# A change to a kernel

A Trainium2 kernel in Tile. Each change is traced through the code before it is run; then its result is given, and at the end why.

## The inputs

From the reference program:

~~~python
D_MODEL = 2048
BATCH = 1
SEQ = 512
DEPTH = 1
GMLP_WIDTH = 1024
GMLP_GROUPS = 8
GMLP_GROUP_DIM = GMLP_WIDTH // GMLP_GROUPS
CHUNK = 128
ATTN_HEADS = 8
HEAD_DIM = 128
ATTN_WIDTH = ATTN_HEADS * HEAD_DIM
Q_LORA_RANK = 512
IDX_HEADS = 16
IDX_HEAD_DIM = 64
IDX_ROPE_DIM = 32
INDEX_TOPK = 256
QUERY_BLOCK = 128
ROPE_THETA = 10000.0
FFN_HIDDEN = -(-8 * D_MODEL // (3 * 256)) * 256
N_MOD = 6
NORM_EPS = 1e-6
COL_UV = 0
COL_QLAT = COL_UV + 2 * GMLP_WIDTH
COL_K = COL_QLAT + Q_LORA_RANK
COL_V = COL_K + ATTN_WIDTH
COL_KIDX = COL_V + ATTN_WIDTH
COL_IDXW = COL_KIDX + IDX_HEAD_DIM
COL_GATE = COL_IDXW + IDX_HEADS
IN_COLS = COL_GATE + 2 * D_MODEL
kernel_name = "hybrid_gmlp_dsa_gated_block"
_drawn_inputs = setup_inputs
def setup_inputs(seed: int = 0) -> dict:
    key = jax.random.key(seed)
    ks = iter(jax.random.split(key, 32))
    f32 = jnp.float32
    def nrm(shape, scale):
        return jax.random.normal(next(ks), shape, f32) * scale
    def gain(shape):
        return 1.0 + 0.1 * jax.random.normal(next(ks), shape, f32)
    L = DEPTH
    return {
        "x": nrm((BATCH, SEQ, D_MODEL), 1.0),
        "c": nrm((BATCH, D_MODEL), 1.0),
        "w_mod": nrm((L, D_MODEL, N_MOD * D_MODEL), 0.5 * D_MODEL ** -0.5),
        "b_mod": nrm((L, N_MOD * D_MODEL), 0.01),
        "g_pre_mix": gain((L, D_MODEL)),
        "g_post_mix": gain((L, D_MODEL)),
        "w_in": nrm((L, D_MODEL, IN_COLS), D_MODEL ** -0.5),
        "gmlp_ln_g": gain((L, GMLP_WIDTH)),
        "gmlp_ln_b": nrm((L, GMLP_WIDTH), 0.02),
        "gmlp_w_s": nrm((L, GMLP_GROUPS, CHUNK, CHUNK), CHUNK ** -0.5),
        "gmlp_b_s": gain((L, GMLP_GROUPS, CHUNK)),
        "q_lat_norm_g": gain((L, Q_LORA_RANK)),
        "w_q_up": nrm((L, Q_LORA_RANK, ATTN_WIDTH), Q_LORA_RANK ** -0.5),
        "w_qidx_up": nrm((L, Q_LORA_RANK, IDX_HEADS * IDX_HEAD_DIM), Q_LORA_RANK ** -0.5),
        "kidx_ln_g": gain((L, IDX_HEAD_DIM)),
        "kidx_ln_b": nrm((L, IDX_HEAD_DIM), 0.02),
        "w_proj_a": nrm((L, GMLP_WIDTH, D_MODEL), GMLP_WIDTH ** -0.5),
        "w_proj_b": nrm((L, ATTN_WIDTH, D_MODEL), ATTN_WIDTH ** -0.5),
        "w_out": nrm((L, D_MODEL, D_MODEL), D_MODEL ** -0.5),
        "g_pre_ffn": gain((L, D_MODEL)),
        "g_post_ffn": gain((L, D_MODEL)),
        "w_ffn_gate": nrm((L, D_MODEL, FFN_HIDDEN), D_MODEL ** -0.5),
        "w_ffn_up": nrm((L, D_MODEL, FFN_HIDDEN), D_MODEL ** -0.5),
        "w_ffn_down": nrm((L, FFN_HIDDEN, D_MODEL), FFN_HIDDEN ** -0.5),
    }
def setup_inputs(seed=0):
    import zlib
    import numpy as np
    out = dict(_drawn_inputs(seed))
    spreads = {}
    factors = {'b_mod': 3.15,
     'gmlp_ln_b': 21.95,
     'q_lat_norm_g': 2.831,
     'kidx_ln_g': 3.442,
     'kidx_ln_b': 8.0,
     'gmlp_ln_g': 2.705}
    for name, (base, spread) in spreads.items():
        noise = np.random.default_rng([zlib.crc32(name.encode()), seed]).standard_normal(out[name].shape)
        drawn = base * np.exp(spread * noise) if base else spread * noise
        out[name] = __import__('jax').numpy.asarray(drawn.astype(out[name].dtype))
    for name, factor in factors.items():
        out[name] = (out[name] * factor).astype(out[name].dtype)
    return out
~~~

## The kernel

This version passes the check below. Parts that the changes do not touch are left out, as marked.

~~~python
from contextlib import ExitStack
import numpy as np
import concourse.bass as bass
import concourse.tile as tile
from concourse import mybir
from concourse.masks import make_identity
F32 = mybir.dt.float32
F32R = mybir.dt.float32r
I32 = mybir.dt.int32
AF = mybir.ActivationFunctionType
ALU = mybir.AluOpType
AX = mybir.AxisListType
P = 128
S = 512
D = 2048
KD = D // P
FF = 5632
KF = FF // P
H = 8
HI = 16
HT = 256
EPS = 1e-6
FILL = -3.3e38
MARK = -3.4028e38
NEG = -1e30
DMA_AHEAD = 4
SPLIT_AHEAD = 2
FILL_UNITS = 5
KA = 5
PREP_RATE = 0.6
MODS_M = 20
LAST = 3
EV_SLACK = 0.0
PE_SLACK = 0.3
V_GPM, V_GOM, V_GPF, V_GOF, V_QG, V_LG, V_LB, N_VEC = 0, 16, 32, 48, 64, 68, 76, 84
class Side:
    def __init__(self, name, gen):
        self.name, self.gen, self.hold, self.ready, self.done = name, gen, 0, 0.0, False
        self.kind, self.arg = "ev", 0.0
        self.advance()
    def advance(self):
        try:
            self.kind, self.arg = next(self.gen)
        except StopIteration:
            self.done = True
class Step:
    def __init__(self, src, mm, n=1024, dur=5.2, post=None, pre=None, cost=0.0):
        self.src, self.mm, self.n, self.dur, self.post, self.pre, self.cost = src, mm, n, dur, post, pre, cost
def build(tc, a, out):
    nc = tc.nc
    with ExitStack() as ctx:
        ctx.enter_context(tc.manual_schedule())
        body(ctx, tc, nc, a, out)
def body(ctx, tc, nc, a, out):
    PSUM = bass.MemoryType.PSUM
    sy, gq = nc.sync, nc.gpsimd
    def tt(o, x, y, op):
        nc.vector.tensor_tensor(out=o, in0=x, in1=y, op=op)
    def ts(o, x, s1, op0, s2=None, op1=None):
        kw = {} if op1 is None else {"op1": op1}
        nc.vector.tensor_scalar(out=o, in0=x, scalar1=s1, scalar2=s2, op0=op0, **kw)
    def stt(o, x, s, y, op0, op1, **kw):
        nc.vector.scalar_tensor_tensor(out=o, in0=x, scalar=s, in1=y, op0=op0, op1=op1, **kw)
    def act(o, x, f, **kw):
        nc.scalar.activation(o, x, f, **kw)
    def f32(t):
        return t.bitcast(F32)
    def split(src, h, l):
        nc.scalar.copy(h, src)
        tt(l, src, f32(h), ALU.subtract)
    def pool(name, side="left", **kw):
        return tc.alloc_tile_pool(name=name, bufs=1, side=side, **kw)
    const = ctx.enter_context(tc.tile_pool(name="const", bufs=1))
    wp = ctx.enter_context(tc.tile_pool(name="wp", bufs=1))
    pp = ctx.enter_context(tc.tile_pool(name="pp", bufs=1, space=PSUM))
    drp = ctx.enter_context(tc.tile_pool(name="drp", bufs=1, space=bass.MemoryType.DRAM))
    def ps_mm(name="ps"):
        return pp.tile([P, 512], F32, name=name, tag="mm", bufs=4)
    def ps_aux(name="pa"):
        return pp.tile([P, 512], F32, name=name, tag="aux", bufs=4)
    def banks(name):
        return [ps_mm(name) if i < 4 else ps_aux(name) for i in range(8)]
    plan = []
# ... lines 84 to 86 left out
    def start(name, gen):
        side.append(Side(name, gen))
        side[-1].ready = max(now["ve"], now["pe"]) + 1.0
        side.sort(key=lambda s: s.name in ("mods", "index"))
# ... lines 91 to 106 left out
    def fetch(i):
        raw = wp.tile([P, 1024], F32, name="wraw", tag="wraw", bufs=3)
        sy.dma_start(raw[:, :plan[i].n], plan[i].src)
        loaded[i] = raw
    def load(i):
        pump()
        if not stream and i < len(plan) and i not in loaded:
            fetch(i)
    stream, used = [], {"row": 0}
    def pump():
        while stream:
            what, i = stream[0]
            if what == "w":
                if i >= 3 and i - 3 not in parts:
                    return
                fetch(i)
            else:
                if len(mods.raw) >= used["row"] + 3:
                    return
                mods.load(i)
            stream.pop(0)
    def divide(i):
        if i < len(plan) and i not in parts:
            while i not in loaded:
                load(i)
            st, raw = plan[i], loaded[i]
            h = wp.tile([P, 1024], F32R, name="wh", tag="wh", bufs=3)
            l = wp.tile([P, 1024], F32R, name="wl", tag="wl", bufs=3)
            split(raw[:, :st.n], h[:, :st.n], l[:, :st.n])
            parts[i] = (h, l)
    def ahead():
        return DMA_AHEAD if prepared["n"] == KD else DMA_AHEAD - 1
    def run():
        post, pcost = None, 0.0
        for i, st in enumerate(plan):
            if post:
                post()
# ... lines 144 to 173 left out
        if post:
            post()
    def mm3(ps, wh, wl, xh, xl, first, last):
        nc.tensor.matmul(ps, wl, xh, start=first, stop=False)
        nc.tensor.matmul(ps, wh, xh, start=False, stop=False)
        nc.tensor.matmul(ps, wh, xl, start=False, stop=last)
    def nat3(ps, xh, xl, wh, wl, first, last):
        nc.tensor.matmul(ps, xl, wh, start=first, stop=False)
        nc.tensor.matmul(ps, xh, wh, start=False, stop=False)
        nc.tensor.matmul(ps, xh, wl, start=False, stop=last)
    ident = const.tile([P, P], F32, name="ident")
    make_identity(nc, ident)
    ones = const.tile([P, P], F32, name="ones")
    nc.vector.memset(ones, 1.0)
    eps = const.tile([P, 1], F32, name="eps")
    nc.vector.memset(eps, EPS)
    vec = const.tile([P, N_VEC], F32, name="vec")
    bmod = const.tile([P, 96], F32, name="bmod")
    macc = const.tile([P, 2, 96], F32, name="macc")
    mod = const.tile([P, 96], F32, name="mod")
    gsm = const.tile([P, KD], F32, name="gsm")
    gsf = const.tile([P, KD], F32, name="gsf")
    gg = const.tile([P, 32], F32, name="gg")
    q_d = drp.tile([H, P, S], F32, name="q_d")
    k_d = drp.tile([H, P, S], F32, name="k_d")
    kn_d = drp.tile([8, P, 512], F32, name="kn_d")
    v_d = drp.tile([H, P, 4, P], F32, name="v_d")
    qi_d = drp.tile([3, 4, P, 512], F32R, name="qi_d")
    x1_d = drp.tile([4, P, D], F32, name="x1_d")
    gg_d = drp.tile([32, P], F32, name="gg_d")
    xpool = pool("xpool")
    Xh = xpool.tile([P, 2, KD, HT], F32R, name="Xh")
    Xl = xpool.tile([P, 2, KD, HT], F32R, name="Xl")
    def two(t):
        return t.rearrange("p (a t) -> p a t", a=2)
    def xm(t, k):
        return t[:, :, k, :]
    def xs(t, k, tok):
        return t[:, tok // 2, k, (tok % 2) * P:(tok % 2) * P + P]
    def rstd_cols(acc, nt):
        pc = ps_aux("pc")
        for t in range(nt):
            nc.tensor.matmul(pc[:, t:t + 1], acc[:, t * P:(t + 1) * P], ones[:, 0:1], start=True, stop=True)
        return pc
    def rstd_of(pc, nt, n, pl):
        r = pl.tile([P, 4], F32, name="rs", tag="rs", bufs=1)
        act(r[:, :nt], pc[:, :nt], AF.Sqrt, bias=eps[:, 0:1], scale=1.0 / n)
        nc.vector.reciprocal(out=r[:, :nt], in_=r[:, :nt])
        return r
    def row_of(r, nt):
        pb = ps_aux("pb")
        for t in range(nt):
            nc.tensor.matmul(pb[:, t * P:(t + 1) * P], r[:, t:t + 1].to_broadcast([P, P]), ident, start=True, stop=True)
        return pb
    def rstd_row(acc, nt, n, pl):
        return row_of(rstd_of(rstd_cols(acc, nt), nt, n, pl), nt)
    class Mods:
        def __init__(self, name, side_, queue, bufs):
            self.pool, self.queue, self.bufs = pool(name, side_), queue, bufs
            self.cb = self.pool.tile([P, D], F32, name="cb")
            self.raw = {}
        def load(self, i):
            self.raw[i] = []
            for hf in range(2):
                w = self.pool.tile([P, 1024], F32, name="modw", tag="modw", bufs=self.bufs)
                self.queue.dma_start(w, a["w_mod"][i, :, hf * 1024:(hf + 1) * 1024])
                self.raw[i].append(w)
        def half(self, i, hf):
            w = self.raw[i][hf]
            stt(w, w, 1.0, self.cb[:, hf * 1024:(hf + 1) * 1024], ALU.mult, ALU.mult, accum_out=macc[:, hf, i:i + 1])
        def end(self, i):
            stt(mod[:, i:i + 1], macc[:, 0, i:i + 1], macc[:, 1, i:i + 1], bmod[:, i:i + 1], ALU.add, ALU.add)
        def gen(self, rows, cost=2.0):
            rows = list(rows)
            if rows:
                self.load(rows[0])
            for n, i in enumerate(rows):
                for hf in range(2):
                    yield "ev", cost
                    self.half(i, hf)
                self.end(i)
                if n + 1 < len(rows):
                    self.load(rows[n + 1])
    gp = pool("gp", "right")
    vg = gp.tile([P, 4, 1024], F32, name="vg")
    u = gp.tile([P, 8, S], F32, name="u")
    mods = Mods("mp", "left", sy, 6)
    stp = pool("stp")
    xt = [stp.tile([P, 4, S], F32, name=f"xt{g}") for g in range(4)]
    rx = stp.tile([P, S], F32, name="rx")
    def xk(k):
        return xt[k // 4][:, k % 4, :]
    def row(i):
        mods.half(i, 0)
        mods.half(i, 1)
        mods.end(i)
        used["row"] += 1
        pump()
    def begin():
        crow = vg[0:1, 0:2, :].rearrange("p a n -> p (a n)")
        sy.dma_start(crow, a["c"].rearrange("(o n) -> o n", o=1))
        for g in range(4):
            sy.dma_start(xt[g], a["xt"][g])
            if g == 1:
                sy.dma_start(bmod, a["b_mod"])
                sy.dma_start(vec, a["vec"])
        stream.extend([("r", 16), ("r", 0), ("w", 0)])
        n, f, i = 1, 0.0, 1
        while n < KD:
            f += 1.0 if i < KA else PREP_RATE
            while f >= 1.0 and n < KD:
                stream.extend([("r", 16 + n), ("r", n)])
                n, f = n + 1, f - 1.0
            stream.append(("w", i))
            i += 1
        pump()
        pcs = []
        for i in range(4):
            pcs.append(ps_mm("pc"))
            nc.tensor.matmul(pcs[i], ones[0:1, :], crow[:, i * 512:(i + 1) * 512], start=True, stop=True)
        sums = [u[:, 4, :], u[:, 5, :]]
        for k in range(KD):
            if k in (6, 10):
                for i in range(2):
                    i += (k - 6) // 2
                    nc.scalar.copy(mods.cb[:, i * 512:(i + 1) * 512], pcs[i])
            sq = sums[k] if k < 2 else stp.tile([P, S], F32, name="sq", tag="sq", bufs=3)
            act(sq, xk(k), AF.Square)
            if k >= 2:
                tt(sums[k % 2], sums[k % 2], sq, ALU.add)
        tt(sums[0], sums[0], sums[1], ALU.add)
        pc = rstd_cols(sums[0], 4)
        row(16)
        r = rstd_of(pc, 4, D, stp)
        row(0)
        pb = row_of(r, 4)
        tt(xk(0), xk(0), pb, ALU.mult)
        nc.scalar.copy(rx, pb)
    def prep(k):
        if k:
            row(k)
        stt(gsm[:, k:k + 1], mod[:, 16 + k:17 + k], 1.0, vec[:, V_GPM + k:V_GPM + k + 1], ALU.add, ALU.mult)
        act(xk(k), xk(k), AF.Identity, bias=mod[:, k:k + 1], scale=gsm[:, k:k + 1])
        nc.scalar.copy(xm(Xh, k), two(xk(k)))
        if k and k + 1 < KD:
            mods.half(17 + k, 0)
        tt(xm(Xl, k), two(xk(k)), f32(xm(Xh, k)), ALU.subtract)
        if k == 0:
            divide(0)
            mods.half(17 + k, 0)
        if k + 1 < KD:
            mods.half(17 + k, 1)
            mods.end(17 + k)
            used["row"] += 1
            pump()
            tt(xk(k + 1), xk(k + 1), rx, ALU.mult)
    cur = {}
    def natural8(w, key, ks, first, last, post=None, pre=None):
        for k in ks:
            def mm(h, l, k=k):
                if k == first:
                    cur[key] = banks(key)
                for c in range(2):
                    for t in range(4):
                        nat3(cur[key][c * 4 + t], xs(Xh, k, t), xs(Xl, k, t), h[:, c * 512:(c + 1) * 512],
                             l[:, c * 512:(c + 1) * 512], k == first, k == last)
            plan.append(Step(a[w][k], mm, post=post if k == last else None,
                             pre=(lambda k=k: pre(k)) if pre else None))
    def feats8(w, key, ks, first, last, post=None, pre=None):
        for k in ks:
            def mm(h, l, k=k):
                if k == first:
                    cur[key] = banks(key)
                for m in range(8):
                    mm3(two(cur[key][m]), h[:, m * P:(m + 1) * P], l[:, m * P:(m + 1) * P], xm(Xh, k), xm(Xl, k),
                        k == first, k == last)
            plan.append(Step(a[w][k], mm, post=post if k == last else None,
                             pre=(lambda k=k: pre(k)) if pre else None))
    def natural4(src, key, nk, lhs, toks, done, pre=None):
        for kk in range(nk // 2):
            def mm(h, l, kk=kk):
                if kk == 0:
                    cur[key] = {t: ps_mm(key) for t in toks}
                for j in range(2):
                    k = 2 * kk + j
                    for t in toks:
                        xh, xl = lhs(k, t)
                        nat3(cur[key][t], xh, xl, h[:, j * 512:(j + 1) * 512], l[:, j * 512:(j + 1) * 512],
                             k == 0, k == nk - 1)
# ... lines 363 to 365 left out
    def ftile(src, ng, xh, xl, bank, done, m=P, n=S, pre=None):
        key = {}
        for g in range(ng):
            def mm(h, l, g=g):
                if g == 0:
                    key["ps"] = bank()
                o = two(key["ps"][:m]) if n == S else key["ps"][:m, :n]
                for j in range(8):
                    k = g * 8 + j
                    mm3(o, h[:, j * m:(j + 1) * m], l[:, j * m:(j + 1) * m], xh(k), xl(k), k == 0, k == ng * 8 - 1)
            plan.append(Step(src(g), mm, n=8 * m, dur=5.2 * n / S, pre=pre if g == 0 else None,
                             post=(lambda: done(key["ps"])) if g == ng - 1 else None))
    def hx(k):
        return xm(Xh, k)
    def lx(k):
        return xm(Xl, k)
    def xlhs(k, t):
        return xs(Xh, k, t), xs(Xl, k, t)
    def prep_by(n):
        while prepared["n"] < min(n, KD):
            prep(prepared["n"])
            prepared["n"] += 1
            if prepared["n"] == KD:
                start("mods", mods.gen(range(32, 32 + MODS_M)))
    def prep_rate(k, n):
        prepared["f"] += n
        while prepared["f"] >= 1.0:
            prepared["f"] -= 1.0
            prep_by(prepared["n"] + 1)
        prep_by(k + 2)
    def gv_half():
        for i in range(8):
            nc.scalar.copy(vg[:, i % 4, (i // 4) * 512:(i // 4) * 512 + 512], cur["gps"][i])
    def u_half():
        for i in range(8):
            nc.scalar.copy(u[:, i, :], cur["ups"][i])
    gw = {}
    def rope(pl, dst, src, heads, half, c, s):
        x1, x2 = src[:, :, 0:half], src[:, :, half:2 * half]
        tm = [pl.tile([P, 256], F32, name=f"rt{i}", tag=f"rt{i}", bufs=1) for i in range(4)]
        t1, t2, t3, t4 = [t[:, :heads * half].rearrange("p (h d) -> p h d", d=half) for t in tm]
        tt(t1, x2, s, ALU.mult)
        tt(t3, x1, c, ALU.mult)
        tt(t2, x1, s, ALU.mult)
        tt(t4, x2, c, ALU.mult)
        tt(dst[:, :, 0:half], t3, t1, ALU.subtract)
        tt(dst[:, :, half:2 * half], t4, t2, ALU.add)
    def tables(pl, *names):
        t = {}
        for n in names:
            t[n] = pl.tile([P, 4, 64 if n[3] == "q" else 16], F32, name=n)
            gq.dma_start(t[n], a[n])
        return t
    def rope_q(pl, tab, dst, src, t):
        rope(pl, dst.rearrange("p (h d) -> p h d", d=P), src.rearrange("p (h d) -> p h d", d=P), 4, 64,
             tab["cosq"][:, t:t + 1, :].to_broadcast([P, 4, 64]), tab["sinq"][:, t:t + 1, :].to_broadcast([P, 4, 64]))
    kx = {}
    def k_out():
# ... lines 424 to 427 left out
        for i in range(8):
            e.append(p.tile([P, 512], F32, name=f"kx{i}"))
# ... lines 430 to 433 left out
        def chain():
            for i in range(8):
                yield "ev", 2.2
                rope_q(p, tab, e[i], e[i], i % 4)
                gq.dma_start(kn_d[i], e[i])
        start("krope", chain())
        g = gw["p"] = pool("gw", "right")
        gw["bs"] = g.tile([P, 8, P], F32, name="bs")
        gw["ws"] = g.tile([P, 8, P], F32, name="ws")
        gw["trw"] = g.tile([P, P], F32, name="trw")
# ... lines 444 to 449 left out
    def gv_end():
# ... lines 451 to 454 left out
        def ln():
            yield "ev", 2.0
            mk = g.tile([P, P], I32, name="mk")
            zero = g.tile([P, P], F32, name="zero")
# ... lines 459 to 462 left out
            mv = g.tile([P, 4, 2], F32, name="gmv")
            for t in range(4):
                act(vg[:, t, :], vg[:, t, :], AF.Gelu_apprx_tanh)
                yield "ev", 1.4
                st = g.tile([P, 2, 6], F32, name="gst", tag="gst", bufs=2)
# ... lines 468 to 470 left out
            sd = g.tile([P, 4], F32, name="gsd")
            rs = g.tile([P, 4], F32, name="grs")
# ... lines 473 to 480 left out
    def u_end():
# ... lines 482 to 485 left out
        ya["h"] = ya["p"].tile([P, 8, S], F32R, name="ya_h")
        ya["l"] = ya["p"].tile([P, 8, S], F32R, name="ya_l")
# ... lines 488 to 490 left out
        def sv():
            act(u[:, 0, :], u[:, 0, :], AF.Gelu_apprx_tanh)
            for w in range(8):
# ... lines 494 to 503 left out
                t0 = g.tile([P, P], F32, name="t0", tag="t0", bufs=1)
                stt(t0, rw[:, :P], vec[:, V_LB + w:V_LB + w + 1], bs[:, w, :], ALU.mult, ALU.add)
                t1 = g.tile([P, 4, P], F32, name="t1", tag="t1", bufs=1)
# ... lines 507 to 515 left out
    def ql_start():
        ql["g0"] = pool("gap0")
        ql["mg"] = [ql["g0"].tile([P, S], F32, name=f"mg{j}") for j in range(3)]
        p = ql["p"] = pool("qlp")
        ql["h"] = p.tile([P, 4, S], F32R, name="qlh")
        ql["l"] = p.tile([P, 4, S], F32R, name="qll")
        tp = ql["tp"] = pool("qtp", "right")
        ql["ac"] = tp.tile([P, S], F32, name="qac")
        ql["raw"] = ql["mg"][:3] + [tp.tile([P, S], F32, name="qraw")]
    def ql_done(m):
        def done(ps):
            raw = ql["raw"][m]
            nc.scalar.copy(raw, ps)
            if m == 0:
                act(ql["ac"], raw, AF.Square)
            else:
                sq = ql["tp"].tile([P, S], F32, name="qsq", tag="qsq", bufs=1)
                act(sq, raw, AF.Square)
                tt(ql["ac"], ql["ac"], sq, ALU.add)
            if m == 3:
                start("qln", qln())
# ... lines 537 to 553 left out
    M = {}
    def m_start():
# ... lines 556 to 559 left out
        M["bias"] = [b.tile([P, P * (i + 1)], F32, name=f"bias{i}") for i in range(4)]
        kk = M["kkp"] = pool("kkp", "right")
        M["tri"] = kk.tile([P, P], F32, name="tri")
        M["idxw"] = kk.tile([P, 4, HI], F32, name="idxw")
        M["kk_h"] = kk.tile([P, S], F32R, name="kk_h")
        M["kk_l"] = kk.tile([P, S], F32R, name="kk_l")
        M["kip"] = pool("kip", "right")
        p = M["p"] = pool("kvp")
        for n in ("kidx_ln_g", "kidx_ln_b"):
            M[n] = p.tile([P, 64], F32, name=n)
# ... lines 570 to 572 left out
    def to_heads(dst_d, c, t, ps):
        o = M["p"].tile([P, 512], F32, name="kT", tag="kT", bufs=2)
        nc.scalar.copy(o, ps)
        gq.dma_start(dst_d[c * 4:(c + 1) * 4, :, t * P:(t + 1) * P].rearrange("h p t -> p h t"),
                     o.rearrange("p (h t) -> p h t", t=P))
    def ki_done(ps):
        kiT = ql["tp"].tile([P, S], F32, name="kiT", tag="qsq", bufs=1)[:80]
        nc.scalar.copy(kiT, ps[:80])
        def chain():
            while any(s.name in ("sv", "qln") and not s.done for s in side):
                yield "wait", 0.0
            yield "pe", 1
# ... lines 585 to 589 left out
            start("kt", kt_chain())
            yield "next", 0.0
            yield "ev", 3.5
            kv = kin.rearrange("p (t d) -> p t d", d=P)
            ts(M["idxw"], kv[:, :, 64:80], float(HI ** -0.5 * 64 ** -0.5), ALU.mult)
            mv = p.tile([P, 4, 2], F32, name="kmv")
            for t in range(4):
                st = p.tile([P, 6], F32, name="kst", tag="kst", bufs=2)
                nc.vector.bn_stats(out=st, in_=kv[:, t, 0:64])
                nc.vector.bn_aggr(out=mv[:, t, :], in_=st)
            sd = p.tile([P, 4], F32, name="ksd")
            rs = p.tile([P, 4], F32, name="krs")
            act(sd, mv[:, :, 1], AF.Sqrt, bias=eps[:, 0:1], scale=1.0)
            kn = M["kip"].tile([P, 4, 64], F32, name="kn")
            for t in range(4):
                ts(kn[:, t, :], kv[:, t, 0:64], mv[:, t, 0:1], ALU.subtract)
            nc.vector.reciprocal(out=rs, in_=sd)
            for t in range(4):
                stt(kn[:, t, :], kn[:, t, :], rs[:, t:t + 1], M["kidx_ln_g"], ALU.mult, ALU.mult)
            tt(kn, kn, M["kidx_ln_b"][:, None, :].to_broadcast([P, 4, 64]), ALU.add)
            yield "ev", 4.0
            rope(p, kn, kn, 4, 16, M["cosi"], M["sini"])
            h = M["kip"].tile([P, 4, 64], F32R, name="knh")
            nc.scalar.copy(h, kn)
            two_ = [M["kip"].tile([P, 4, 2, 64], F32, name=f"ks{i}") for i in range(2)]
            for i in range(2):
                nc.scalar.copy(two_[0][:, :, i, :], f32(h))
            tt(two_[1][:, :, 0, :], kn, f32(h), ALU.subtract)
            nc.vector.tensor_copy(two_[1][:, :, 1, :], two_[1][:, :, 0, :])
            yield "pe", 2
            pt = [ps_aux("kt") for _ in range(2)]
# ... lines 621 to 628 left out
        def kt_chain():
            x, p = {}, M["p"]
            def fetch(i):
                if i < 8:
                    x[i] = p.tile([P, 512], F32, name="kn", tag="kn", bufs=2)
                    gq.dma_start(x[i], kn_d[i])
            fetch(0)
            yield "next", 0.0
            yield "next", 0.0
            for i in range(8):
                fetch(i + 1)
                yield "next", 0.0
                yield "pe", 1
                pt = ps_aux("kt")
                for hh in range(4):
                    nc.tensor.transpose(pt[:, hh * P:(hh + 1) * P], x[i][:, hh * P:(hh + 1) * P], ident)
                yield "ev", 0.1
                to_heads(k_d, i // 4, i % 4, pt)
        start("ki", chain())
    ftile(lambda g: a["w_ki"][g], 2, hx, lx, ps_aux, ki_done, m=80)
    def evac(ps):
        if "p" not in M:
            drain("ki")
        out_ = {}
        for n, t in enumerate(ps):
            out_[t] = M["p"].tile([P, 512], F32, name="kev", tag="kev", bufs=4)
            nc.scalar.copy(out_[t], ps[t])
        return out_
    def rope_heads(dst_d, c, last=False):
        def done(ps):
# ... lines 659 to 661 left out
            def chain():
                for t0 in range(0, 4, 2):
                    rs = []
                    for t in range(t0, t0 + 2):
                        yield "ev", 2.2
                        x = p.tile([P, 512], F32, name="krope", tag="krope", bufs=3)
# ... lines 668 to 681 left out
    def v_done(c):
        def done(ps):
            for t, e in evac(ps).items():
                gq.dma_start(v_d[c * 4:(c + 1) * 4, :, t, :].rearrange("h p d -> p h d"),
                             e.rearrange("p (h d) -> p h d", d=P))
        return done
    def qi_done(c):
        def done(ps):
# ... lines 690 to 692 left out
            def chain():
                for t in ps:
# ... lines 695 to 699 left out
                    for g in range(2):
                        q = p.tile([P, 512], F32R, name="qs", tag="krope", bufs=3)
# ... lines 702 to 712 left out
                    for g in range(2):
                        o = p.tile([P, 512], F32R, name="qiT", tag="kT", bufs=2)
# ... lines 715 to 721 left out
    def qlhs(k, t):
        return ql["h"][:, k, t * P:(t + 1) * P], ql["l"][:, k, t * P:(t + 1) * P]
    def index():
        def me():
            return [s for s in side if s.name == "index"][0]
        while "ki" not in M:
            yield "wait", 0.0
        bias, tri = M["bias"], M["tri"]
        ix = M["ixp"] = pool("ixp", "right")
        nc.vector.tensor_copy(bias[0], tri)
        low = ix.tile([P, P], F32, name="low")
        ts(low, tri, FILL / NEG, ALU.mult)
        m8 = ix.tile([P, 4, 8], F32, name="m8")
        todo = [(i, c * 2 + g) for c in range(2) for i in (3, 2, 1) for g in range(2)]
        gran = {}
        def fetch(n):
            if n < len(todo) and n not in gran and f"qi{todo[n][1] // 2}" in M:
                i, g = todo[n]
                gran[n] = ix.tile([P, 512], F32R, name="qT", tag="qT", bufs=2)
                gq.dma_start(gran[n], qi_d[i - 1, g])
        for c in range(2):
# ... lines 743 to 747 left out
            for n, i in enumerate((3, 2, 1)):
                w, acc = P * (i + 1), bias[i]
                h = 0
                while h < 8:
# ... lines 752 to 763 left out
                    for q in pl:
                        rl = ix.tile([P, S], F32, name="rl", tag="rl", bufs=3)
# ... lines 766 to 783 left out
    def chunk(w, c, nk, lhs, toks, done, pre=None):
        natural4(lambda kk: a[w][c, kk], f"{w}{c}", nk, lhs, toks, done, pre)
    G = {}
    def g_start():
# ... lines 788 to 793 left out
        ql["mg"] += [G["gap"].tile([P, S], F32, name=f"mg{j}") for j in range(3, 14)]
        G["ybp"] = pool("ybp")
        G["yb"] = G["ybp"].tile([P, 8, S], F32, name="yb")
# ... lines 797 to 804 left out
        ql["mg"] += [g2.tile([P, S], F32, name=f"mg{j}") for j in range(14, KD)]
# ... lines 806 to 808 left out
    def attention():
        at = G["atp"] = pool("atp", "right")
        bias = M["bias"]
        units = [(h, pr) for h in range(H) for pr in ((0, 3), (1, 2))]
        hd, soft, trans, yps = {}, {}, {}, {}
        def fetch(h):
            if h < H:
                t = [at.tile([P, S], F32, name=n, tag=n, bufs=2) for n in ("qh", "kh", "vh")]
                gq.dma_start(t[0], q_d[h])
                gq.dma_start(t[1], k_d[h])
                gq.dma_start(t[2].rearrange("p (t d) -> p t d", d=P), v_d[h])
                hd[h] = t
        def parts_(pr):
            return [(pr[0], 0), (pr[1], P * (pr[0] + 1))]
        def values(n):
            h, pr = units[n]
            if pr[0] == 0:
                yps[h] = ps_mm("yp")
            pT, vh = trans.pop(n), hd[h][2]
            for i, o in parts_(pr):
                for w in range(i + 1):
                    nc.tensor.matmul(yps[h][:, i * P:(i + 1) * P], vh[:, w * P:(w + 1) * P],
                                     pT[:, o + w * P:o + (w + 1) * P], start=(w == 0), stop=(w == i))
# ... lines 832 to 834 left out
        for s in range(len(units) + 2):
# ... lines 836 to 857 left out
            if s < len(units):
                pr = units[s][1]
                sc = soft[s] = at.tile([P, 640], F32, name="sc", tag="sc", bufs=2)
                mx = at.tile([P, 2], F32, name="mx", tag="mx", bufs=2)
                sm = at.tile([P, 2], F32, name="sm", tag="sm", bufs=2)
# ... lines 863 to 871 left out
            if 1 <= s <= len(units):
                n = s - 1
                pT = trans[n] = at.tile([P, 640], F32, name="pT", tag="pT", bufs=2)
# ... lines 875 to 881 left out
    def gate(w, j, dst, pre=None):
        ftile(lambda g: a[w][j, g], 2, hx, lx, ps_mm, lambda ps: act(dst(), ps, AF.Tanh, scale=0.5), pre=pre)
    def project(w, j, dst, pre=None):
        def done(ps):
            stt(dst(), dst(), 1.0, ps, ALU.add, ALU.mult)
            if w == "w_proj_b":
                tt(ql["mg"][j], ql["mg"][j], dst(), ALU.add)
                merged(j)
        ftile(lambda g: a[w][j], 1, lambda k: two(ya["h"][:, k, :]), lambda k: two(ya["l"][:, k, :]), ps_mm, done,
              pre=pre)
    def gated_a(j):
        gate("w_ga", j, lambda j=j: ql["mg"][j])
        project("w_proj_a", j, lambda j=j: ql["mg"][j])
    gated_a(0)
    chunk("w_qi", 0, 4, qlhs, range(1, 4), qi_done(0))
# ... lines 897 to 902 left out
    for j in range(2, KD):
        gated_a(j)
    gb = {}
    def gb_of(j):
        def tile_():
            if j not in gb:
                gb[j] = G["gbp"].tile([P, S], F32, name="gb", tag="gb", bufs=4)
            return gb[j]
        return tile_
    def b_start():
        drain("after")
        for h in range(H):
            split(G["yb"][:, h, :], ya["h"][:, h, :], ya["l"][:, h, :])
        G["ybp"].release()
        G["gbp"] = pool("gbp")
    def merged(j):
        if j == KD - 4:
            start("merge", merge_all())
        elif j > KD - 4:
            split(two(ql["mg"][j]), xm(Xh, j), xm(Xl, j))
    def merge_all():
        for j in range(KD - 3):
            yield "ev", 0.7
            split(two(ql["mg"][j]), xm(Xh, j), xm(Xl, j))
    first = True
    for j in list(range(KD - 3, KD)) + list(range(KD - 3)):
        gate("w_gb", j, gb_of(j), pre=b_start if first else None)
        first = False
        if j < KD - 3:
            project("w_proj_b", j, gb_of(j))
    for j in range(KD - 3, KD):
        project("w_proj_b", j, gb_of(j))
    O = {}
    def o_start():
        drain("merge", "mods")
        G["mods"].pool.release()
        G["g2"].release()
        G["gbp"].release()
        G["gap"].release()
        ql["g0"].release()
        ya["p"].release()
        O["p"] = p = pool("op")
        O["fp"] = [pool("fp0", "right")]
        stt(gg[:, 0:16], mod[:, 32:48], 0.5, vec[:, V_GOM:V_GOM + 16], ALU.mult, ALU.mult)
        tt(gg[:, 16:32], mod[:, 80:96], vec[:, V_GOF:V_GOF + 16], ALU.mult)
        stt(gsf, mod[:, 64:80], 1.0, vec[:, V_GPF:V_GPF + 16], ALU.add, ALU.mult)
        O["row"] = p.tile([P, D], F32, name="ggrow")
        def rows():
            yield "pe", 1
            pg = ps_aux("pg")
            nc.tensor.transpose(pg[:32, :P], gg, ident)
            yield "ev", 0.1
            e = p.tile([32, P], F32, name="gge")
            nc.scalar.copy(e, pg[:32, :P])
            gq.dma_start(gg_d, e)
            gq.dma_start(O["row"], gg_d[0:16].rearrange("a b -> (a b)").partition_broadcast(P))
        start("rows", rows())
    def mix_start(hf):
        p = O["p"]
        O["mix", hf] = p.tile([P, 2, D], F32, name="mix", tag="mix", bufs=2)
        O["ssq", hf] = p.tile([P, 2, 4], F32, name="ssq", tag="ssq", bufs=2)
    def x_load(hf, i):
        if i == 0:
            drain("mix")
            O["x", hf] = O["p"].tile([P, 2, D], F32, name="xn", tag="xn", bufs=1)
        t, c = i // 4, (i % 4) * 512
        gq.dma_start(O["x", hf][:, t, c:c + 512], a["x"][hf * 2 + t, :, c:c + 512])
    def mix_done(hf, g):
        mix, ssq = O["mix", hf], O["ssq", hf]
        for t in range(2):
            for c in range(2):
                ps, o = O["ps"][t, c], g * 1024 + c * 512
                junk = O["p"].tile([P, 512], F32, name="junk", tag="junk", bufs=2)
                act(junk, ps, AF.Square, scale=0.5, accum_out=ssq[:, t, g * 2 + c:g * 2 + c + 1])
                tt(mix[:, t, o:o + 512], ps, O["row"][:, o:o + 512], ALU.mult)
        if g == 1:
            start("mix", mix_chain(hf))
    def sum_of(ssq, p):
        s = p.tile([P, 1], F32, name="rc", tag="rc", bufs=4)
        nc.vector.reduce_sum(out=s, in_=ssq, axis=AX.X)
        return s
    def root(s):
        act(s, s, AF.Sqrt, bias=eps[:, 0:1], scale=1.0 / D)
    def inv(s):
        nc.vector.reciprocal(out=s, in_=s)
    def mix_chain(hf):
        p, mix, ssq, xn = O["p"], O["mix", hf], O["ssq", hf], O["x", hf]
        ss2 = p.tile([P, 2, 2], F32, name="ss2", tag="ss2", bufs=2)
        def part(x, t, c):
            return x[:, t, c * 1024:(c + 1) * 1024]
        def add(t, c):
            stt(part(mix, t, c), part(mix, t, c), r[t], part(xn, t, c), ALU.mult, ALU.add)
        def square(t, c):
            junk = p.tile([P, 1024], F32, name="junk2", tag="junk2", bufs=1)
            act(junk, part(mix, t, c), AF.Square, accum_out=ss2[:, t, c:c + 1])
            gq.dma_start(x1_d[hf * 2 + t][:, c * 1024:(c + 1) * 1024], part(mix, t, c))
        def norm(t):
            for c in range(2):
                act(part(xn, t, c), part(mix, t, c), AF.Copy, scale=r2[t][:, 0:1])
# ... lines 1002 to 1034 left out
        for kk in range(0, KD, 4):
# ... lines 1036 to 1041 left out
            for j in range(4):
                yield "ev", 0.4
                k = kk + j
                h2 = p.tile([P, HT], F32, name="h2", tag="h2", bufs=2)
                act(h2, pt[j // 2][:, (j % 2) * HT:(j % 2) * HT + HT], AF.Identity, bias=mod[:, 48 + k:49 + k],
                    scale=gsf[:, k:k + 1])
                nc.scalar.copy(Xh[:, hf, k, :], h2)
                tt(Xl[:, hf, k, :], h2, f32(Xh[:, hf, k, :]), ALU.subtract)
    for hf in range(2):
        for g in range(2):
            for k in range(KD):
                def mm(h, l, hf=hf, g=g, k=k):
                    if k == 0:
                        O["ps"] = {(t, c): ps_mm("po") for t in range(2) for c in range(2)}
                    for t in range(2):
                        for c in range(2):
                            nat3(O["ps"][t, c], xs(Xh, k, hf * 2 + t), xs(Xl, k, hf * 2 + t),
                                 h[:, c * 512:(c + 1) * 512], l[:, c * 512:(c + 1) * 512], k == 0, k == KD - 1)
                def pre(hf=hf, g=g, k=k):
                    if hf == 0 and g == 0 and k == 0:
                        o_start()
                    if g == 0 and k == 8:
                        mix_start(hf)
                    if g == 1 and k < 8:
                        x_load(hf, k)
                plan.append(Step(a["w_out"][g, k], mm, dur=2.6, pre=pre,
                                 post=(lambda hf=hf, g=g: mix_done(hf, g)) if k == KD - 1 else None))
    hid = {}
    def hid_of(j):
        if j not in hid:
            hid[j] = O["fp"][-1].tile([P, S], F32, name=f"hid{j}")
        return hid[j]
    def unit(j, hf, pre=None):
        n, o = (S, 0) if hf is None else (HT, hf * HT)
        sg = {}
        def gate_done(ps):
            sg[0] = O["fp"][0].tile([P, S], F32, name="sg", tag="sg", bufs=2)
            act(sg[0][:, :n], ps[:, :n], AF.Silu)
        def up_done(ps):
            tt(hid_of(j)[:, o:o + n], sg[0][:, :n], ps[:, :n], ALU.mult)
        xh = hx if hf is None else lambda k: Xh[:, hf, k, :]
        xl = lx if hf is None else lambda k: Xl[:, hf, k, :]
        ftile(lambda g: a["w_ffn_gate"][j, g], 2, xh, xl, ps_mm, gate_done, n=n, pre=pre)
        ftile(lambda g: a["w_ffn_up"][j, g], 2, xh, xl, ps_mm, up_done, n=n)
    def f_start():
        drain("mix")
        O["p"].release()
        O["fp"].append(pool("fp1", "right"))
    for j in range(FILL_UNITS):
        unit(j, 0)
    for j in range(FILL_UNITS):
        unit(j, 1, f_start if j == 0 else None)
    for j in range(FILL_UNITS, KF):
        unit(j, None)
    E = {}
    def d_start():
        xpool.release()
        p = E["p"] = pool("dp")
        E["row"] = p.tile([P, D], F32, name="frow")
        gq.dma_start(E["row"], gg_d[16:32].rearrange("a b -> (a b)").partition_broadcast(P))
        E["f"] = p.tile([P, 4, 1024], F32, name="fo")
        E["x1"] = p.tile([P, 4, D], F32, name="x1")
        E["ssq"] = p.tile([P, 4, 4], F32, name="fssq")
    def d_split(k):
        hh = E["p"].tile([P, S], F32R, name="hh", tag="hh", bufs=3)
        hl = E["p"].tile([P, S], F32R, name="hl", tag="hl", bufs=3)
        split(hid[k], hh, hl)
        E[k] = hh, hl
    def f_of(t, g, c):
        return E["f"][:, t, c * 512:(c + 1) * 512] if g == 0 else hid[t * 2 + c]
    def d_evac(t, g):
        for c in range(2):
            ps = E["ps"][t, c]
            o = g * 1024 + c * 512
            junk = E["p"].tile([P, 512], F32, name="junk", tag="junk", bufs=2)
            act(junk, ps, AF.Square, accum_out=E["ssq"][:, t, g * 2 + c:g * 2 + c + 1])
            tt(f_of(t, g, c), ps, E["row"][:, o:o + 512], ALU.mult)
    def d_mm(t, k, h, l):
        hh, hl = E[k]
        for c in range(2):
            nat3(E["ps"][t, c], hh[:, t * P:(t + 1) * P], hl[:, t * P:(t + 1) * P], h[:, c * 512:(c + 1) * 512],
                 l[:, c * 512:(c + 1) * 512], k == 0, k == KF - 1)
    def d_end(t):
        d_evac(t, 1)
        r = sum_of(E["ssq"][:, t, :], E["p"])
        root(r)
        inv(r)
        f, o = E["f"][:, t, :], out[t]
        stt(f, f, r, E["x1"][:, t, :1024], ALU.mult, ALU.add)
        sy.dma_start(o[:, :1024], f)
        for c in range(2):
            f, n = f_of(t, 1, c), 1024 + c * 512
            stt(f, f, r, E["x1"][:, t, n:n + 512], ALU.mult, ALU.add)
            sy.dma_start(o[:, n:n + 512], f)
    for g in range(2):
        for k in range(KF):
            def mm(h, l, g=g, k=k):
                if k == 0:
                    b = banks("dn")
                    E["ps"] = {(t, c): b[t * 2 + c] for t in range(4) for c in range(2)}
                if g == 0 or k < KF - LAST:
                    for t in range(4):
                        d_mm(t, k, h, l)
                    return
                E["w", k] = h, l
                for t in range(4 if k == KF - 1 else 0):
                    for kk in range(KF - LAST, KF):
                        d_mm(t, kk, *E["w", kk])
                    d_end(t)
            def pre(g=g, k=k):
                if g == 0 and k == 0:
                    d_start()
                    d_split(0)
                    d_split(1)
                if k + 2 < KF:
                    d_split(k + 2)
                elif g == 0:
                    d_split(k + 2 - KF)
                if g == 1 and k == 4:
                    for t in range(4):
                        gq.dma_start(E["x1"][:, t, :], x1_d[t])
            def post(g=g):
                for t in range(4):
                    d_evac(t, 0)
            plan.append(Step(a["w_ffn_down"][g, k], mm, pre=pre, post=post if g == 0 and k == KF - 1 else None))
    begin()
    prep_by(1)
    run()
    E["p"].release()
    O["fp"][1].release()
    O["fp"][0].release()
def _rope(seq, dim):
    inv = (np.float32(1.0) / (np.float32(10000.0) ** (np.arange(0, dim, 2, dtype=np.float32) / np.float32(dim))))
    ang = np.arange(seq, dtype=np.float32)[:, None] * inv.astype(np.float32)[None, :]
    return np.cos(ang), np.sin(ang)
def _tiles(w, g=8, m=P):
    K, M = w.shape
    return w.reshape(K // (P * g), g, P, M // m, m).transpose(3, 0, 2, 1, 4).reshape(M // m, K // (P * g), P, g * m)
def _col(v, n):
    return np.asarray(v).reshape(n, P).T
# ... lines 1182 to 1221 left out
def program(shapes):
    import concourse.bacc as bacc
    nc = bacc.Bacc("TRN2", target_bir_lowering=False, num_devices=1)
    aps = {n: nc.dram_tensor(f"in_{n}_dram", s, F32, kind="ExternalInput").ap() for n, s in shapes.items()}
    out = nc.dram_tensor("out_0_dram", (4, P, D), F32, kind="ExternalOutput").ap()
    with tile.TileContext(nc) as tc:
        build(tc, aps, out)
    return nc
def kernel(**inputs):
    from concourse.bass_utils import run_bass_kernel_spmd
    arrays = layout(inputs)
    nc = program({n: v.shape for n, v in arrays.items()})
    r = run_bass_kernel_spmd(nc, [{f"in_{n}_dram": v for n, v in arrays.items()}], core_ids=[0])
    got = np.asarray(r.results[0]["out_0_dram"])
    return np.ascontiguousarray(got.reshape(1, S, D))
~~~

## The check

Each version is built for the chip and then run in the instruction-level simulator with its race detector on. The run must end, and the outputs must be finite and agree with the reference within bounds. A version can fail by a data race, a semaphore race, a deadlock, NaN or inf, wrong values, a read of memory that it has not written, or a refusal by the build. The simulator fills memory that was never written with NaN and refuses most reads of bytes that still belong to an earlier tile. Tile gives a tile its slot at its first write; tiles of one tag take their slots in the order in which the code first writes them, while other ready work may be reordered; a deadlock over slots is found when the kernel is built.

## Change 1, to the kernel above

~~~diff
--- before.py
+++ after.py
@@ -29,7 +29,7 @@
 KA = 5
 PREP_RATE = 0.6
 MODS_M = 20
-LAST = 3
+LAST = 5
 EV_SLACK = 0.0
 PE_SLACK = 0.3
 V_GPM, V_GOM, V_GPF, V_GOF, V_QG, V_LG, V_LB, N_VEC = 0, 16, 32, 48, 64, 68, 76, 84
@@ -130,8 +130,9 @@
             while i not in loaded:
                 load(i)
             st, raw = plan[i], loaded[i]
-            h = wp.tile([P, 1024], F32R, name="wh", tag="wh", bufs=3)
-            l = wp.tile([P, 1024], F32R, name="wl", tag="wl", bufs=3)
+            p, n = (wp, 3) if i < len(plan) - LAST + 3 else (E["p"], LAST - 3)
+            h = p.tile([P, 1024], F32R, name="wh", tag="wh", bufs=n)
+            l = p.tile([P, 1024], F32R, name="wl", tag="wl", bufs=n)
             split(raw[:, :st.n], h[:, :st.n], l[:, :st.n])
             parts[i] = (h, l)
     def ahead():
@@ -327,7 +328,7 @@
             used["row"] += 1
             pump()
             tt(xk(k + 1), xk(k + 1), rx, ALU.mult)
-    cur = {}
+    cur, E = {}, {}
     def natural8(w, key, ks, first, last, post=None, pre=None):
         for k in ks:
             def mm(h, l, k=k):
@@ -589,7 +590,7 @@
             p = M["p"]
             start("kt", kt_chain())
             yield "next", 0.0
-            yield "ev", 3.5
+            yield "ev", 2.2
             kv = kin.rearrange("p (t d) -> p t d", d=P)
             ts(M["idxw"], kv[:, :, 64:80], float(HI ** -0.5 * 64 ** -0.5), ALU.mult)
             mv = p.tile([P, 4, 2], F32, name="kmv")
@@ -603,12 +604,14 @@
             kn = M["kip"].tile([P, 4, 64], F32, name="kn")
             for t in range(4):
                 ts(kn[:, t, :], kv[:, t, 0:64], mv[:, t, 0:1], ALU.subtract)
+            yield "next", 1.4
             nc.vector.reciprocal(out=rs, in_=sd)
             for t in range(4):
                 stt(kn[:, t, :], kn[:, t, :], rs[:, t:t + 1], M["kidx_ln_g"], ALU.mult, ALU.mult)
             tt(kn, kn, M["kidx_ln_b"][:, None, :].to_broadcast([P, 4, 64]), ALU.add)
-            yield "ev", 4.0
+            yield "next", 1.0
             rope(p, kn, kn, 4, 16, M["cosi"], M["sini"])
+            yield "next", 1.0
             h = M["kip"].tile([P, 4, 64], F32R, name="knh")
             nc.scalar.copy(h, kn)
             two_ = [M["kip"].tile([P, 4, 2, 64], F32, name=f"ks{i}") for i in range(2)]
@@ -906,7 +909,7 @@
     def gb_of(j):
         def tile_():
             if j not in gb:
-                gb[j] = G["gbp"].tile([P, S], F32, name="gb", tag="gb", bufs=4)
+                gb[j] = G["gbp"].tile([P, S], F32, name="gb", tag="gb", bufs=6)
             return gb[j]
         return tile_
     def b_start():
@@ -916,21 +919,21 @@
         G["ybp"].release()
         G["gbp"] = pool("gbp")
     def merged(j):
-        if j == KD - 4:
+        if j == KD - 6:
             start("merge", merge_all())
-        elif j > KD - 4:
+        elif j > KD - 6:
             split(two(ql["mg"][j]), xm(Xh, j), xm(Xl, j))
     def merge_all():
-        for j in range(KD - 3):
+        for j in range(KD - 5):
             yield "ev", 0.7
             split(two(ql["mg"][j]), xm(Xh, j), xm(Xl, j))
     first = True
-    for j in list(range(KD - 3, KD)) + list(range(KD - 3)):
+    for j in list(range(KD - 5, KD)) + list(range(KD - 5)):
         gate("w_gb", j, gb_of(j), pre=b_start if first else None)
         first = False
-        if j < KD - 3:
+        if j < KD - 5:
             project("w_proj_b", j, gb_of(j))
-    for j in range(KD - 3, KD):
+    for j in range(KD - 5, KD):
         project("w_proj_b", j, gb_of(j))
     O = {}
     def o_start():
@@ -1062,8 +1065,8 @@
                         o_start()
                     if g == 0 and k == 8:
                         mix_start(hf)
-                    if g == 1 and k < 8:
-                        x_load(hf, k)
+                    if g == 1 and 4 <= k < 12:
+                        x_load(hf, k - 4)
                 plan.append(Step(a["w_out"][g, k], mm, dur=2.6, pre=pre,
                                  post=(lambda hf=hf, g=g: mix_done(hf, g)) if k == KD - 1 else None))
     hid = {}
@@ -1092,47 +1095,52 @@
     for j in range(FILL_UNITS):
         unit(j, 1, f_start if j == 0 else None)
     for j in range(FILL_UNITS, KF):
-        unit(j, None)
-    E = {}
+        unit(j, None, (lambda: d_split(0)) if j == KF - 1 else None)
     def d_start():
         xpool.release()
         p = E["p"] = pool("dp")
         E["row"] = p.tile([P, D], F32, name="frow")
         gq.dma_start(E["row"], gg_d[16:32].rearrange("a b -> (a b)").partition_broadcast(P))
         E["f"] = p.tile([P, 4, 1024], F32, name="fo")
-        E["x1"] = p.tile([P, 4, D], F32, name="x1")
         E["ssq"] = p.tile([P, 4, 4], F32, name="fssq")
+        E["sum"] = p.tile([P, 4], F32, name="fsum")
     def d_split(k):
-        hh = E["p"].tile([P, S], F32R, name="hh", tag="hh", bufs=3)
-        hl = E["p"].tile([P, S], F32R, name="hl", tag="hl", bufs=3)
+        p, n = (E["p"], 3) if "p" in E else (O["fp"][1], 1)
+        hh = p.tile([P, S], F32R, name="hh", tag="hh", bufs=n)
+        hl = p.tile([P, S], F32R, name="hl", tag="hl", bufs=n)
         split(hid[k], hh, hl)
         E[k] = hh, hl
     def f_of(t, g, c):
         return E["f"][:, t, c * 512:(c + 1) * 512] if g == 0 else hid[t * 2 + c]
-    def d_evac(t, g):
-        for c in range(2):
-            ps = E["ps"][t, c]
-            o = g * 1024 + c * 512
-            junk = E["p"].tile([P, 512], F32, name="junk", tag="junk", bufs=2)
-            act(junk, ps, AF.Square, accum_out=E["ssq"][:, t, g * 2 + c:g * 2 + c + 1])
-            tt(f_of(t, g, c), ps, E["row"][:, o:o + 512], ALU.mult)
-    def d_mm(t, k, h, l):
+    def x1_of(t, c):
+        return hid[8 + t * 4 + c]
+    def d_evac(t, g, c):
+        ps = E["ps"][t, c]
+        o = g * 1024 + c * 512
+        junk = E["p"].tile([P, 512], F32, name="junk", tag="junk", bufs=2)
+        act(junk, ps, AF.Square, accum_out=E["ssq"][:, t, g * 2 + c:g * 2 + c + 1])
+        tt(f_of(t, g, c), ps, E["row"][:, o:o + 512], ALU.mult)
+    def d_mm(t, c, k, h, l):
         hh, hl = E[k]
-        for c in range(2):
-            nat3(E["ps"][t, c], hh[:, t * P:(t + 1) * P], hl[:, t * P:(t + 1) * P], h[:, c * 512:(c + 1) * 512],
-                 l[:, c * 512:(c + 1) * 512], k == 0, k == KF - 1)
+        nat3(E["ps"][t, c], hh[:, t * P:(t + 1) * P], hl[:, t * P:(t + 1) * P], h[:, c * 512:(c + 1) * 512],
+             l[:, c * 512:(c + 1) * 512], k == 0, k == KF - 1)
+    def d_add(t, c, r):
+        f, o = f_of(t, c // 2, c % 2), c * 512
+        stt(f, f, r, x1_of(t, c), ALU.mult, ALU.add)
+        sy.dma_start(out[t][:, o:o + 512], f)
     def d_end(t):
-        d_evac(t, 1)
-        r = sum_of(E["ssq"][:, t, :], E["p"])
-        root(r)
+        r = E["p"].tile([P, 1], F32, name="rd", tag="rd", bufs=4)
+        act(r, E["ssq"][:, t, 3:4], AF.Sqrt, bias=E["sum"][:, t:t + 1], scale=1.0 / D)
+        for late in E.pop("late", ()):
+            d_add(*late)
         inv(r)
-        f, o = E["f"][:, t, :], out[t]
-        stt(f, f, r, E["x1"][:, t, :1024], ALU.mult, ALU.add)
-        sy.dma_start(o[:, :1024], f)
-        for c in range(2):
-            f, n = f_of(t, 1, c), 1024 + c * 512
-            stt(f, f, r, E["x1"][:, t, n:n + 512], ALU.mult, ALU.add)
-            sy.dma_start(o[:, n:n + 512], f)
+        for c in range(4 if t == 3 else 2):
+            d_add(t, c, r)
+        E["late"] = [(t, c, r) for c in range(2, 4)]
+    def d_sum(t):
+        s = E["sum"][:, t:t + 1]
+        nc.vector.reduce_sum(out=s, in_=E["ssq"][:, t, 0:3], axis=AX.X)
+        ts(s, s, 1.0 / D, ALU.mult, EPS, ALU.add)
     for g in range(2):
         for k in range(KF):
             def mm(h, l, g=g, k=k):
@@ -1141,28 +1149,33 @@
                     E["ps"] = {(t, c): b[t * 2 + c] for t in range(4) for c in range(2)}
                 if g == 0 or k < KF - LAST:
                     for t in range(4):
-                        d_mm(t, k, h, l)
+                        for c in range(2):
+                            d_mm(t, c, k, h, l)
                     return
                 E["w", k] = h, l
                 for t in range(4 if k == KF - 1 else 0):
-                    for kk in range(KF - LAST, KF):
-                        d_mm(t, kk, *E["w", kk])
+                    ks = range(KF - LAST, KF)
+                    for c, kk in [(c, kk) for c in range(2) for kk in ks] if t else [(c, kk) for kk in ks for c in range(2)]:
+                        d_mm(t, c, kk, *E["w", kk])
+                    d_evac(t, 1, 0)
+                    d_sum(t)
+                    d_evac(t, 1, 1)
                     d_end(t)
             def pre(g=g, k=k):
                 if g == 0 and k == 0:
                     d_start()
-                    d_split(0)
                     d_split(1)
                 if k + 2 < KF:
                     d_split(k + 2)
                 elif g == 0:
                     d_split(k + 2 - KF)
-                if g == 1 and k == 4:
-                    for t in range(4):
-                        gq.dma_start(E["x1"][:, t, :], x1_d[t])
+                if g == 1 and k in range(26, 30):
+                    for c in range(4):
+                        gq.dma_start(x1_of(k - 26, c), x1_d[k - 26][:, c * 512:(c + 1) * 512])
             def post(g=g):
                 for t in range(4):
-                    d_evac(t, 0)
+                    for c in range(2):
+                        d_evac(t, 0, c)
             plan.append(Step(a["w_ffn_down"][g, k], mm, pre=pre, post=post if g == 0 and k == KF - 1 else None))
     begin()
     prep_by(1)
~~~

### Trace

1. The diff in order.
- `LAST` goes from 3 to 5.
- `divide` puts the last `LAST - 3 = 2` weight pairs into `E["p"]`, tags `wh`/`wl`, 2 slots each.
- `E` is created beside `cur`, before the plan, and the later `E = {}` goes.
- The `ki` chain gets other yields.
- `gb` gets 6 slots. The merge constants go from 3 and 4 to 5 and 6.
- `x_load` moves to `4 <= k < 12`.
- `d_split(0)` moves to the last FFN unit's `pre`, with its tiles in `O["fp"][1]`.
- `x1` moves from a pool tile to `hid[8..23]`, loaded at k 26 to 29.
- `d_evac`, `d_mm`, `d_end`, `d_add` and `d_sum` work per half, with new tiles `fsum` and `rd`.
- The final matmul order changes and covers k 39 to 43.

2. `E` in `divide`: is it bound at the first call? `begin()`/`prep_by(1)` come after `cur, E = {}, {}`. The conditional evaluates `E["p"]` only for i >= len(plan) - 2, which are g=1, k=42 and 43. `d_start` ran at g=0, k=0, so the pool exists.

3. Weight slots: steps k=39..43 of g=1 store `E["w", k] = h, l`, and their matmuls all wait until k=43. Pairs 39, 40 and 41 take the three `wp` slots, which 36, 37 and 38 free with their ordinary matmuls (k < KF-LAST = 39). Pairs 42 and 43 take the two slots in `dp`. That is five pairs held in five slots. `wraw` is freed at each split, since only `split` reads it. The weights side closes.

4. The same question for the other operand, since `d_mm` also does `hh, hl = E[k]`. The final step runs kk = 39, 40, 41, 42, 43 for each t, so the activation splits of all five k must be live together. `d_split` allocates with `p, n = (E["p"], 3) if "p" in E else (O["fp"][1], 1)`, tags `hh`/`hl`. After `d_start` that means 3 slots per tag.

5. Ordinary trips on those tags: `pre` at g=0, k=0 writes splits 1 and 2, and k=1 writes 3, which fills three slots. k=2 writes 4 and needs split 1 free; its readers are the matmuls of k=1, already issued. A middle trip, g=1, k=20, writes 22 and needs 19 free, whose readers were in step 19. Both proceed.

6. Last trips, g=1:
- `pre` at k=37 writes 39, needing 36, freed by step 36.
- `pre` at k=38 writes 40, needing 37, freed by step 37.
- `pre` at k=39 writes 41, needing 38, freed by step 38.
- `pre` at k=40 calls `d_split(42)`. The slots hold 39, 40 and 41. The k=39 step issued no matmul; it only stored `E["w", 39]` and did not return through the `k < KF - LAST` branch. Split 39 is read only inside the k=43 step, and last by t=3.

7. Is there an escape for split 42? Its slot needs the release of 39, 40 or 41, and a release depends on all accessors. The last accessors are the matmuls at t=3, k=43. On the TensorE queue those stand after t=0's matmuls with kk=42, which read `E[42]`. `tc.manual_schedule()` in `build` covers the whole body and makes TensorE issue its matmuls in the order written, so t=3 cannot overtake t=0. Split 42 waits for t=3, t=3 stands behind t=0/kk=42, and that matmul waits for split 42. This is a cycle.

8. Could another constant supply two more slots? The tiles in `O["fp"][1]` serve only split 0 of the first pass. The end of g=0 calls `d_split(0)` and `d_split(1)` with `"p" in E` true, so those use the 3-slot tag too. The former code held 41, 42 and 43 for `LAST = 3` in exactly three slots, so its count matched. With 5 the need is five and the supply three. The omitted part of `run` can shift when `divide` runs, but not the accessors of split 39. The cycle stands.

9. Early `d_split(0)`: `hid[0]` was written by unit 0 in both halves before the last unit. `O["fp"][1]` exists since `f_start`. Step g=0, k=0 reads `E[0]`. Printed tiles live then are about 3.1 (const) + 36 (`wp`) + 64 (Xh/Xl) + 14 (`fp0`) + 78 (hid 5..43) + 4 = 199 KiB, under about 208.

10. Space in the down phase: `dp` holds 8 + 16 + 12 + 4 + 16 = 56 KiB plus small tiles. With about 135 KiB elsewhere that is near 191 KiB, so no refusal for room.

11. `x1` in `hid[8..23]`: the last readers are g=1 splits 8..23, with 23 issued at k=21, and the loads start at k=26. `f_of` uses `hid[0..7]`, disjoint from them. Tile 8 + t*4 + c reaches 23 at most. Every byte of each [P, 512] tile is loaded before `d_add`.

12. Tail arithmetic: `d_sum` gives (s0+s1+s2)/D + EPS, and `act(... scale=1.0/D, bias=sum)` adds s3/D before the root, as before. Columns 0 and 1 come from g=0, 2 from `d_evac(t,1,0)`, which precedes `d_sum`, and 3 from `d_evac(t,1,1)`. `late` of t is added during t+1, and t=3 does all four columns itself. `rd` has 4 slots for 4 values. Operands are SBUF, with one PSUM input at most. Values would be right.

13. Gates: five early `gb` tiles plus the current one fill 6 slots, matching. `merged` starts the merge at j=10, the last of `range(KD - 5)`, covering 0..10; 11..15 split directly, after all gate matmuls that read Xh. `x_load` ends at k=11, before `mix_chain` starts at k=15. The `next` yields with nonzero arguments are handled in omitted lines of `run`, so nothing is concluded there.

14. Weighing: the one fault is the `hh`/`hl` count, five splits held against three slots, independent of timing. It is a slot cycle rather than overwritten data, because a tile's slot is not handed over before its last reader. The forecast is a deadlock, found while the kernel is built, before any value is computed.

Verdict before the run: it deadlocks (chance of passing: 3 in 100).

### Result

The version deadlocked.

~~~text
DeadlockException: Deadlock detected!
Tile hh_19162 (needed by I-19164, InstTensorCopy from kernel.py::69) is waiting for a slot of tag 'hh' (without tag= or offset=, a tile's tag is its name) of pool 'dp' (bufs=3); all of that tag's slots are held by hh_19084, hh_19118, hh_19152.
If the tiles on a line above must be live at the same time, raise bufs= for their tag or give some of them another tag.
  line 1246, in kernel: nc = program({n: v.shape for n, v in arrays.items()})
  line 1240, in program: with tile.TileContext(nc) as tc:
~~~

## Trying a fix

Step 6 found it, and step 7 closes the cycle: `hh_19162` is split 42, and `hh_19084`, `hh_19118` and `hh_19152` are splits 39, 40 and 41 in pool `dp`, `bufs=3`. `LAST` splits must stay live, so `hh` and `hl` both need `LAST` slots.

~~~diff
--- before.py
+++ after.py
@@ -1106,5 +1106,5 @@
         E["sum"] = p.tile([P, 4], F32, name="fsum")
     def d_split(k):
-        p, n = (E["p"], 3) if "p" in E else (O["fp"][1], 1)
+        p, n = (E["p"], LAST) if "p" in E else (O["fp"][1], 1)
         hh = p.tile([P, S], F32R, name="hh", tag="hh", bufs=n)
         hl = p.tile([P, S], F32R, name="hl", tag="hl", bufs=n)
~~~

Splits 39 to 43 then hold five slots per tag; split 43 takes the slot of 38, whose matmuls were already issued. The four added tiles cost 8 KiB, so `dp` holds about 64 KiB beside about 135 KiB, near 199 KiB of about 208. The weight pairs already fit. Risk remains in what the deadlock hid: the new `ki` yields in left-out scheduling lines, and the late `x1` loads and tail values, which read as sound. Chance of passing: 90 in 100.

The patched version passed the check.

The pass confirms that the slot count was the fault, and the check found no second one behind it; the patched version was not run on a chip. The patch cures it, adds no ordering and keeps the whole change, including `LAST = 5`. It gives up 8 KiB per partition for the four added tiles. The weight tags already hold five pairs, so no other printed place needs mending. The space totals were counted, not reported by the run.

## Why change 1 failed

A slot passes on only after its last reader, as the message's line on tiles live at the same time implies, so a tag needs as many slots as tiles that must be live together. The matmul order that closes the cycle is the order written, which `tc.manual_schedule()` in `build` fixes on TensorE. Before the change, `LAST = 3` matched the three slots.

On a chip. The build stops while the instructions are being ordered, so no program exists and nothing reaches a chip.

The trace in hindsight. The forecast was right. Steps 6 and 7 decided it, and step 4 had asked the question of the second operand. Steps 8 and 13 touch omitted lines of `run` without resting the finding on them. The pass of the patched version, which keeps `LAST = 5`, supports the closings in steps 3, 9, 10, 11, 12 and 13, with five weight pairs held as step 3 counts them.

To carry over. When a change defers the matmuls of several steps to a later one, count the live tiles of every operand those matmuls read, and compare each count with its own tag's bufs, not only for the weights the change already enlarged.
